# Two-layer conditioned encoder with attention, convolution and gated feed-forward

A Trainium2 kernel in Tile, and a series of changes to it. Each change is traced through the code, then its result is given.

The kernel keeps the activations as eight tiles `x[j]` of 128 features by 768 tokens, in groups of 512 and 256 tokens, and runs two layers on them: a mixer with attention and a convolution branch, then a gated feed-forward part. Projections use float32r weights and activations split into hi and lo parts, with three TensorE matmuls per product that accumulate in `ps` banks. A Python clock model decides the order of emission: `tick` advances it, `due` holds delayed steps, and the attention, convolution and `token_sums` generators are stepped between matmuls. Tile gives slots by tag (`act`, `sp`, `PT`, `G`, `ps`, `raw` and others) and adds the semaphores for the dependencies it sees in emission order. The keys in `done`, `wait`, forced calls and in places only the modelled delays keep a reader's emission behind its writer's.

## The inputs

The reference program's inputs, by name, type and shape:

~~~text
x_prompt: float32 [1, 512, 1024]
x_sample: float32 [1, 256, 1024]
c_prompt: float32 [1, 1024]
c_sample: float32 [1, 1024]
rel_bias: float32 [32, 8]
norm1_g: float32 [2, 1024]
norm2_g: float32 [2, 1024]
w_ada: float32 [2, 1024, 6144]
b_ada: float32 [2, 6144]
w_in: float32 [2, 1024, 2560]
q_norm_g: float32 [2, 64]
k_norm_g: float32 [2, 64]
conv_dw_w: float32 [2, 31, 512]
conv_dw_b: float32 [2, 512]
conv_ln_g: float32 [2, 512]
conv_ln_b: float32 [2, 512]
w_out: float32 [2, 1024, 1024]
w_up: float32 [2, 1024, 5632]
ffn_dw_w: float32 [2, 3, 2816]
w_down: float32 [2, 2816, 1024]
~~~

## The kernel

This version passes the check below. Parts that the changes do not touch are left out, as marked.

~~~python
import heapq
import math
from contextlib import ExitStack
import numpy as np
import concourse.bass as bass
import concourse.tile as tile
from concourse import mybir
from concourse._compat import with_exitstack
from concourse.masks import make_identity
F32 = mybir.dt.float32
F32R = mybir.dt.float32r
AF = mybir.ActivationFunctionType
ALU = mybir.AluOpType
PSUM = bass.MemoryType.PSUM
P = 128
D = 1024
NT = 768
S0, S1 = 512, 256
GROUPS = ((0, S0), (S0, S1))
L = 2
KD = D // P
HD = 64
NH = 8
DFF = 2816
NF = DFF // P
TAPS = 31
PAD = TAPS // 2
OFF1 = S0 + PAD
UPW = NT + 3 * PAD
ACW = NT + PAD
EPS = 1e-6
BIG = 1e30
CHUNKS = (4, 4, 4, 4, 2, 4)
RAW = 5
ACT = 28
EARLY = 3.0
NEAR = 0.8
HALF = NT // 2
SEVEN = (NF + 1, 6)
SUMS_FROM = (NF, 1)
SUMS_RATE = (0.6, 0.75)
AR = 2
PAIRS = 4
ADA_MIX = (2, 20)
ADA_FFN = (2, 56)
RATES = (0.7, 0.7, 0.5, 0.8)
GAPS = (0.9, 0.9, 0.6)
AT_DELAY = (0.5, 2.5, 2.2, 2.0)
LN_DELAY = (1.6, 2.0, 1.6, 1.0)
QK_DELAY = (3.0, 2.5)
TILE_GAP = (0.8, 0.5)
SUM_DELAY = (1.0, 8.0)
SQ_DELAY = (0.0, 1.0)
LIVE = 5
NORM_ACT = True
class Times:
    def __init__(self):
        self.free = {}
        self.ready = {}
    def of(self, *aps):
        return max([self.ready.get(a.tensor.name, 0.0) for a in aps] or [0.0])
def _width(a):
    return math.prod(list(a.shape)[1:])
class Engine:
    def __init__(self, times, engine, name):
        self.t, self.e, self.name = times, engine, name
        times.free[name] = 0.0
    def cost(self, op, out, ins, kw):
        n = max(_width(out), max([_width(a) for a in ins] or [0]) if op == "tensor_reduce" else 0)
        space = any(a.space == PSUM for a in ins)
        if self.name == "DVE":
# ... lines 72 to 80 left out
    def __getattr__(self, op):
        f = getattr(self.e, op)
        def call(*args, par=1, **kw):
            named = [kw[k] for k in ("out", "accum_out") if isinstance(kw.get(k), bass.AP)]
            ins = [a for k, a in kw.items() if isinstance(a, bass.AP) and k not in ("out", "accum_out")]
            plain = [a for a in args if isinstance(a, bass.AP)]
            outs = named if "out" in kw else plain[:1] + named
            ins += plain if "out" in kw else plain[1:]
            r = f(*args, **kw)
            t = self.t
            start = max(t.free[self.name], t.free["PE"] - EARLY if self.name != "PE" else 0.0, t.of(*ins))
            if self.name == "PE":
                if op == "transpose":
                    d, late = 0.109, 0.2
                else:
                    m = args[2] if len(args) > 2 else kw["rhs"]
                    n = _width(m)
                    d = (n * 0.4336 + 7 if m.dtype == F32R else max(n * 1.7, 200)) / 1e3 / par
                    late = 0.2
                t.free["PE"] = start + d
                end = start + d + late
            else:
                end = t.free[self.name] = start + self.cost(op, outs[0], ins, kw)
                end += 0.06
            for o in outs:
# ... lines 106 to 109 left out
def encoder(ctx: ExitStack, tc: tile.TileContext, xT, cT, rel_bias, onehot, nlog, wada, wadaT, wada_g2, bada,
# ... lines 111 to 114 left out
    V, S, G = (Engine(times, e, n) for e, n in ((nc.vector, "DVE"), (nc.scalar, "ACT"), (nc.gpsimd, "POOL")))
    pool = lambda name, bufs, **k: ctx.enter_context(tc.tile_pool(name=name, bufs=bufs, **k))
# ... lines 117 to 124 left out
    def at(name):
        return act.tile([P, NT], F32R, tag="act", name=name)
    def af(name):
        return act.tile([P, NT], F32, tag="act", name=name)
    def wide(name, w, kind=F32):
        return act.tile([P, w], kind, tag="wide", name=name, bufs=5)
    def bank(name):
        return psum.tile([P, 512], F32, tag="ps", name=name)
    busy = [0]
    def tmp(name, held=True):
        busy[0] += held
        return att.tile([P, 512], F32, tag="sp", name=name, bufs=6)
    def st(name, n):
        return small.tile([P, n], F32, tag=f"s{n}", name=name)
    clock = [0.0]
    times.free["PE"] = 0.0
    seq = [0]
    due = []
    near = [0.0]
    done = set()
    demand = {}
    side = {"gen": None, "gap": 1.0, "acc": 0.0}
    conv_bg = {"gen": None, "rate": 0.0, "acc": 0.0}
    def after(dt, fn):
        seq[0] += 1
        heapq.heappush(due, (clock[0] + dt, seq[0], fn))
    def task(fn, *aps):
        state = []
        def run():
            if not state:
                state.append(1)
                fn()
        after(max(times.of(*aps) - clock[0], 0.0), run)
        return run
    def run_due():
        while due and due[0][0] <= clock[0] + near[0]:
            heapq.heappop(due)[2]()
    def conv_step(force=False):
        if conv_bg["gen"] is not None and (force or conv_bg["acc"] >= 0.86):
            conv_bg["acc"] -= 0.86
            if next(conv_bg["gen"], 0) == 0:
                conv_bg["gen"] = None
    def side_step():
        if side["gen"] is not None and next(side["gen"], 0) == 0:
            side["gen"] = None
    def tick(dt, main=True):
        clock[0] += dt
        times.free["PE"] = clock[0]
        run_due()
        if main:
            feed()
        if conv_bg["gen"] is not None:
            conv_bg["acc"] = min(conv_bg["acc"] + dt * conv_bg["rate"], 2.0)
            conv_step()
        if main and side["gen"] is not None:
            side["acc"] = min(side["acc"] + dt, 1.5 * side["gap"])
            if side["acc"] >= side["gap"]:
                side["acc"] -= side["gap"]
                side_step()
    def wait(*keys):
        for key in keys:
            while key not in done:
                if key in demand:
                    demand.pop(key)()
                elif due:
                    t, _, fn = heapq.heappop(due)
                    clock[0] = max(clock[0], t)
                    fn()
                elif side["gen"] is not None:
                    side_step()
                elif conv_bg["gen"] is not None:
                    conv_step(True)
                else:
                    raise RuntimeError(f"nothing left to emit for {key}")
    ident = const.tile([P, P], F32, name="ident")
    make_identity(nc, ident)
    ones = const.tile([P, 1], F32, name="ones")
    V.memset(ones, 1.0)
    mhalf = const.tile([P, 16], F32, name="mhalf")
    V.memset(mhalf, -0.5)
    sel = const.tile([P, 2], F32, name="sel")
    V.memset(sel, 0.0)
    for j in range(4):
        for g in range(2):
            V.tensor_copy(sel[32 * j:32 * j + 32, g:g + 1], ident[32 * j:32 * j + 32, 32 * j + g:32 * j + g + 1])
    def load_const(name, src):
        t = const.tile(list(src.shape), F32, name=name)
        nc.sync.dma_start(t, src)
        return t
    c_sb = load_const("c_sb", cT)
    sc = const.tile([P, KD, 32], F32, name="sc")
    V.memset(sc, 0.0)
    S.activation(sc[:, :, 0:2], c_sb, AF.Silu)
    bada_sb = load_const("bada_sb", bada)
    ng_sb = load_const("ng_sb", norm_g)
    qkg_sb = load_const("qkg_sb", qk_g)
    x = [const.tile([P, NT], F32, name=f"x{j}") for j in range(KD)]
    for j in range(KD):
        nc.sync.dma_start(x[j], xT[:, j, :])
    stream = []
    def ada_items(l, kind, js):
        return [("a", l, kind, j, q) for j in js for q in range(2)]
    def layer_items(l):
        mix = [w_in[l, u] for u in range(20)]
        mix += [w_out[l, u] for u in range(8)]
        ff, u0, f = [], 0, 0
        pend, later = 0, []
        for n, nk in enumerate(CHUNKS):
            hold = nk if n == len(CHUNKS) - 1 else 1
            for i in range(nk):
                ups = [w_up[l, 2 * f], w_up[l, 2 * f + 1]]
                if f < SEVEN[l]:
                    ff += [("w", a) for a in ups]
                else:
                    ff += [("A", ups[0]), ("G", ups[1]), ("S", None)] + later + [("B", None), ("R", None)]
                    later = []
                f += 1
                if i == hold - 1:
                    later = [("w", w_down[l, u0 + q]) for q in range(pend)]
                    u0 += pend
                if f <= SEVEN[l] or n == len(CHUNKS) - 1 and i == nk - 1:
                    ff += later
                    later = []
            pend = nk
        ff += [("w", w_down[l, u0 + q]) for q in range(pend)]
        return [("w", a) for a in mix], ff
    def spread(items, extra, first, last):
        out, n = [], 0
        for i, it in enumerate(items):
            out.append(it)
            while n < len(extra) and i >= first + n * (last - first) / len(extra):
                out.append(extra[n])
                n += 1
        return out
    for l in range(L):
# ... lines 260 to 267 left out
        stream += mix + ff
    def source(it):
        if it[0] == "a":
            return wada[it[3] + KD * (it[2] == 2), it[4]]
# ... lines 272 to 278 left out
    def load_ahead(most=RAW):
        while len(loaded) < len(stream):
            it = stream[len(loaded)]
            sums = any(a[0] in "AGSBR" for a in stream[state["item"]:len(loaded) + 1])
            if it[0] in "SBR":
                loaded.append(None)
                continue
            if state["raws"] >= min(most, RAW - sums):
                return
            r = wraw.tile([P, 8 * P], F32, tag="raw", name=f"raw{len(loaded)}")
            nc.sync.dma_start(r, source(it))
            loaded.append(r)
            state["raws"] += 1
    mod = [const.tile([P, 48, 2], F32, name=f"mod{l}") for l in range(L)]
    A = [const.tile([P, 2, KD, 2], F32, name=f"A{l}") for l in range(L)]
    opened = {}
    def ada_rows(ps, w, k0):
        for k in range(w.shape[1]):
            c = 32 * ((k0 + k) % 4)
            nc.tensor.matmul(ps[c:c + 32, :256], sc[:, k0 + k, :], w[:, k, :],
                             start=(k0 + k < 4), stop=(k0 + k >= 4), tile_position=(0, c))
        clock[0] += 0.13 * w.shape[1]
    def ada_columns(l, kind, j, ps):
        r = small.tile([P, 256], F32, tag="ar", name=f"ar{l}{kind}{j}", bufs=AR)
        S.activation(r, ps[:, :256], AF.Copy)
        def second():
            p2 = bank(f"adb{l}{kind}{j}")
            cols = (8 + j, j) if kind == 0 else (32 + j, 24 + j) if kind == 1 else (16 + 2 * j, 17 + 2 * j)
            for i, c in enumerate(cols):
                nc.tensor.matmul(p2[:, 2 * i:2 * i + 2], r[:, i * P:(i + 1) * P], sel, start=True, stop=True)
            for i, c in enumerate(cols):
                V.tensor_scalar_add(mod[l][:, c, :], p2[:, 2 * i:2 * i + 2], bada_sb[:, l, c:c + 1])
            if kind < 2:
                V.tensor_scalar(A[l][:, kind, j, :], mod[l][:, cols[0], :], 1.0, ng_sb[:, l, kind, j:j + 1],
                                        op0=ALU.add, op1=ALU.mult)
            clock[0] += 0.4
            done.add(("mod", l, kind, j))
        after(0.8, second)
# ... lines 317 to 324 left out
    def condition_rows():
        for g in range(2):
            t = rows[g] = att.tile([P, 1024], F32, tag="PT", name=f"cr{g}", bufs=3)
# ... lines 328 to 332 left out
        rows["out"] = att.tile([P, 1024], F32, tag="PT", name="cro", bufs=3)
# ... lines 334 to 350 left out
    def consume():
# ... lines 352 to 365 left out
        else:
# ... lines 367 to 369 left out
            if it[0] == "B":
                state["live"] -= 1
                held["b"] = True
                hi, lo = (whl.tile([P, 4 * P], F32R, tag=f"{c}b", name=f"w{c}{n}", bufs=1) for c in "hl")
            else:
                hi = whl.tile([P, 8 * P], F32R, tag="hi", name=f"wh{n}")
                lo = whl.tile([P, 8 * P], F32R, tag="lo", name=f"wl{n}")
            {"w": whole, "A": first_block, "S": sums, "B": last_block, "R": differences}[it[0]](n, r, hi, lo)
            ready.append((hi, lo, n))
            if it[0] != "w" or n >= 3:
                return
        state["raws"] -= 1
        load_ahead()
    open_low = set()
    low_of = {}
    def whole(n, r, hi, lo, freed=1):
        S.activation(hi, r, AF.Copy)
        if n < 3:
            (G if n < 2 else V).tensor_tensor(lo, r, hi.bitcast(F32), op=ALU.subtract)
        else:
            def low():
                if n in open_low:
                    open_low.remove(n)
                    S.activation(lo, r, AF.Copy, scale=-1.0)
                    nc.gpsimd.dma_start(out=lo, in_=r, accum_op=ALU.add)
                    state["raws"] -= freed
                    load_ahead()
            open_low.add(n)
            low_of[n] = low
            after(0.8, low)
    def in_turn(n, steps):
        left = list(steps)
        def go():
            if left:
                left.pop(0)[0]()
                if left:
                    after(max(times.of(*left[0][1]) - clock[0], 0.0), go)
        def force():
            while left:
                left.pop(0)[0]()
        low_of[n] = force
        go()
    def split(hi, lo, r):
        return [(lambda: S.activation(hi, r, AF.Copy), (r,)), (lambda: V.tensor_tensor(lo, r, hi.bitcast(F32), op=ALU.subtract), (hi,))]
    def first_block(n, r, hi, lo):
        held["a"] = r
        in_turn(n, split(hi, lo, r))
    def sums(n, r, hi, lo):
        a, g = held["a"], held["g"]
        s = held["s"] = wraw.tile([P, 8 * P], F32, tag="raw", name=f"sum{n}")
        state["raws"] += 1
        def add():
            V.tensor_tensor(s[:, :512], g[:, :512], g[:, 512:], op=ALU.add)
            V.tensor_tensor(s[:, 512:], s[:, :512], a[:, :512], op=ALU.subtract)
        held["sums"] = n
        in_turn(n, [(add, ())] + split(hi, lo, s))
    def last_block(n, r, hi, lo):
        held["last"] = n
        in_turn(n, split(hi[:, :512], lo[:, :512], held["g"][:, 512:]))
    def differences(n, r, hi, lo):
# ... lines 430 to 433 left out
        def add():
            V.tensor_tensor(g[:, :512], a[:, :512], g[:, :512], op=ALU.subtract)
            V.tensor_tensor(g[:, 512:], a[:, 512:], s[:, 512:], op=ALU.subtract)
        def freed():
            V.tensor_tensor(lo, g, hi.bitcast(F32), op=ALU.subtract)
            state["raws"] -= 3
            load_ahead()
# ... lines 441 to 453 left out
    def release(n=1):
        state["live"] -= n
    def kslices(u):
        return [(u[0][:, k * P:(k + 1) * P], u[1][:, k * P:(k + 1) * P]) for k in range(8)]
    def three(ps, wh, wl, xh, xl, first, last):
        nc.tensor.matmul(ps, wl, xh, start=first, stop=False)
        nc.tensor.matmul(ps, wh, xl, start=False, stop=False)
        nc.tensor.matmul(ps, wh, xh, start=False, stop=last)
    def span(g):
        o, w = GROUPS[g]
        return slice(o, o + w)
# ... lines 465 to 477 left out
    def rowcast(r, n, name):
        p = bank(name)
        for i in range(n):
            nc.tensor.transpose(p[:, i * P:(i + 1) * P], r[:, i:i + 1].to_broadcast([P, P]), ident)
        return p
    def rstd(p, n, scale, name):
        v = st(name + "v", 16)
        V.tensor_scalar(v[:, :n], p, scale, EPS, op0=ALU.mult, op1=ALU.add)
        r = st(name + "r", 16)
        G.tensor_tensor(r[:, :n], v[:, :n], mhalf[:, :n], op=ALU.pow)
        return r
    def square_sums(l, h, g, hs):
# ... lines 490 to 493 left out
        def add(j):
            sq = tmp(f"sq{tag}{j}", False)
            S.activation(sq[:, :w], x[j][:, span(g)], AF.Square)
            after(SQ_DELAY[1], lambda: gather(j, sq))
# ... lines 498 to 510 left out
        def cast(r):
            rb = rowcast(r, n, f"nb{tag}")
            clock[0] += 0.11 * n
            for j in range(KD):
                after(0.3 + TILE_GAP[g] * j, lambda j=j: tile_of(j, rb))
        def tile_of(j, rb):
            if hs[j] is None:
                hs[j] = (at(f"h{l}{h}_{j}h"), at(f"h{l}{h}_{j}l"))
            wait(("mod", l, h, j))
            modulate(l, h, j, (g,), hs[j], (rb[:, :w],), G)
        return add
    def modulate(l, h, j, groups, h2, rb, lo_engine):
        parts = []
        for g, r in zip(groups, rb):
            w = GROUPS[g][1]
            t = tmp(f"t{l}{h}{j}{g}", False)[:, :w]
            V.tensor_tensor(t, x[j][:, span(g)], r, op=ALU.mult)
            V.tensor_scalar(t, t, A[l][:, h, j, g:g + 1], mod[l][:, 24 * h + j, g:g + 1], op0=ALU.mult, op1=ALU.add)
            parts.append((t, h2[0][:, span(g)], h2[1][:, span(g)]))
        for t, hi, lo in parts:
            S.activation(hi, t, AF.Copy)
        for t, hi, lo in parts:
            lo_engine.tensor_tensor(lo, t, hi.bitcast(F32), op=ALU.subtract)
        for g in groups:
            done.add(("h", l, h, j, g))
    def accumulate(l, gate, ot, g, ps):
        V.scalar_tensor_tensor(x[ot][:, span(g)], ps, mod[l][:, gate + ot, g:g + 1], x[ot][:, span(g)],
                                       op0=ALU.mult, op1=ALU.add)
    def part(l, gate, xs, name):
        nk = len(xs)
        for q in range(nk):
            u = kslices(unit())
            for i in range(8 // nk):
# ... lines 544 to 548 left out
    def last_part(l, gate, xs, name, nxt, need=None):
        us = []
        for g, (o, w) in enumerate(GROUPS):
            if need:
                wait((need, g))
            add = nxt and square_sums(*nxt[:2], g, nxt[2])
            for ot in range(KD):
                if g == 0 and ot % 2 == 0:
                    us.append(kslices(unit()))
                ps = bank(f"{name}_{ot}{g}")[:, :w]
                for k in range(4):
                    three(ps, *us[ot // 2][4 * (ot % 2) + k], xs[k - 4][0][:, span(g)], xs[k - 4][1][:, span(g)], k == 0, k == 3)
                    tick(3 * (w / 2400 + 0.003))
                accumulate(l, gate, ot, g, ps)
                if nxt:
                    after(SQ_DELAY[0], lambda add=add, ot=ot: add(ot))
                else:
                    nc.sync.dma_start(yT[:, ot, span(g)], x[ot][:, span(g)])
                if g == 1 and ot % 2:
                    release()
    def setup():
# ... lines 570 to 574 left out
        qs = const.tile([P, L], F32, name="qs_sb")
# ... lines 576 to 578 left out
    bt = dram.tile([NH, 1024], F32, name="bt")
    def bias_by_distance():
        rb_sb = const.tile([32, NH], F32, name="rb_sb")
# ... lines 582 to 594 left out
    def bias_table(l, h):
        t = att.tile([P, 896], F32, tag="G", name=f"G{l}_{h}", bufs=3)
        a = bt[h:h + 1, :]
        nc.sync.dma_start(t, bass.AP(tensor=a.tensor, offset=a.offset, ap=[[1, P], [1, 896]]))
        tables.append(t)
    def backward(a):
        (ps, pn), (fs, fn) = a.ap
        return bass.AP(tensor=a.tensor, offset=a.offset + fs * (fn - 1), ap=[[ps, pn], [-fs, fn]])
    def mixer(l, K, hs, nxt):
# ... lines 604 to 647 left out
        def centre(g):
# ... lines 649 to 653 left out
            sq = []
            def one(i):
                if i < 4:
                    z = acc[i][:, o2:o2 + w]
                    V.tensor_tensor(z, z, mb[:, :w], op=ALU.subtract)
                    sq.append(tmp(f"ls{l}{g}{i}", False))
                    S.activation(sq[i][:, :w], z, AF.Square)
                if i > 1:
                    V.tensor_tensor(sq[i - 1][:, :w], sq[i - 2][:, :w], sq[i - 1][:, :w], op=ALU.add)
                if i < 4:
                    after(LN_DELAY[0] * n / 4, lambda: one(i + 1))
                else:
                    after(LN_DELAY[1], lambda: variance(g, sq[3]))
# ... lines 667 to 678 left out
        def scale_shift(g, r):
# ... lines 680 to 686 left out
            zs = [a[:, o2:o2 + w] for a in acc]
            def one(i):
                if i < 4:
                    if cat[4 + i] is None:
                        cat[4 + i] = (at(f"cch{l}{i}"), at(f"ccl{l}{i}"))
                    z = zs[i]
                    V.tensor_tensor(z, z, rb[:, :w], op=ALU.mult)
                    S.activation(z, z, AF.Silu, scale=K["cv"][:, l, 1, i:i + 1], bias=K["cv"][:, l, 2, i:i + 1])
                    S.activation(cat[4 + i][0][:, span(g)], z, AF.Copy)
                if i > 0:
                    hi, lo = cat[3 + i]
                    V.tensor_tensor(lo[:, span(g)], zs[i - 1], hi[:, span(g)].bitcast(F32), op=ALU.subtract)
                if i < 4:
                    after(LN_DELAY[3] * w / S0, lambda: one(i + 1))
                else:
                    done.add(("conv", g))
            one(0)
        def tokens(hh, name, evacuate):
            us = [unit() for _ in range(2)]
            us = [(a.rearrange("p (k n) -> p k n", k=4), b.rearrange("p (k n) -> p k n", k=4)) for a, b in us]
            for pr in range(3):
                ps = bank(f"{name}{l}{hh}{pr}")
                for a in range(2):
                    sl = slice((2 * pr + a) * P, (2 * pr + a + 1) * P)
                    for k in range(KD):
                        three(ps[:, a * 256:(a + 1) * 256], hs[k][0][:, sl], hs[k][1][:, sl],
                              us[k // 4][0][:, k % 4, :], us[k // 4][1][:, k % 4, :], k == 0, k == KD - 1)
                        tick(0.33)
                evacuate(pr, ps)
            release(2)
        def values(hh):
            for hp in (2 * hh, 2 * hh + 1):
                vt[hp] = af(f"v{l}_{hp}")
            def evacuate(pr, ps):
                for i in range(2):
                    S.activation(vt[2 * hh + i][:, pr * 256:(pr + 1) * 256].rearrange("p (a n) -> p a n", a=2),
                                         ps.rearrange("p (a n) -> p a n", a=2)[:, :, i * P:(i + 1) * P], AF.Copy)
            tokens(hh, "v", evacuate)
            done.add(("v", hh))
        def qk(hh, t):
            dst = (qT, kT)[t]
            for hp in (2 * hh, 2 * hh + 1):
                dst[hp] = af(f"{'qk'[t]}T{l}_{hp}")
            gain = K["qs"][:, l:l + 1] if t == 0 else K["qkg"][:, l, 1:2]
            def evacuate(pr, ps):
# ... lines 732 to 735 left out
                def moments():
# ... lines 737 to 740 left out
                    after(QK_DELAY[0], lambda: scale(r))
                def scale(r):
                    qn = tmp(f"hn{tag}")
                    V.tensor_tensor(heads(qn), heads(ps), r[:, :8].unsqueeze(2).to_broadcast([P, 8, HD]), op=ALU.mult)
                    after(QK_DELAY[1], lambda: turn(qn))
                def turn(qn):
                    pt = bank(f"hb{tag}")
                    for a in range(2):
                        for i in range(2):
                            nc.tensor.transpose(pt[:, i * 256 + a * P:i * 256 + (a + 1) * P],
                                                qn[:, a * 256 + i * P:a * 256 + (i + 1) * P], ident)
                    clock[0] += 0.45
                    busy[0] -= 1
                    for i in range(2):
                        S.activation(dst[2 * hh + i][:, pr * 256:(pr + 1) * 256], pt[:, i * 256:(i + 1) * 256],
                                             AF.Copy, scale=gain)
                    if pr == 2:
                        done.add(("qk"[t], hh))
                after(0.6, moments)
            tokens(hh, "qk"[t], evacuate)
        def attention():
            steps = [(hp, g, qh, s, qi) for hp in range(4) for g, (o, w) in enumerate(GROUPS) for qh in range(w // 256)
                     for s in range(2) for qi in range(2)]
            live = [0]
            pts = {}
            for n in range(3):
                bias_table(l, n)
            base = len(tables) - 3
            last = {}
            for n, (hp, g, qh, s, qi) in enumerate(steps):
                last[2 * hp + s] = n
            def start(n):
                hp, g, qh, s, qi = steps[n]
                o, w = GROUPS[g]
                i = 2 * qh + qi
                nk = w // P
                tag = f"{l}{hp}{g}{i}{s}"
                ps = bank(f"s{tag}")
                nc.tensor.matmul(ps[:, :w], qT[hp][64 * s:64 * s + 64, o + i * P:o + (i + 1) * P],
                                 kT[hp][64 * s:64 * s + 64, o:o + w], start=True, stop=True)
                hold = {}
                nm = st(f"nm{tag}", 1)
                den = small.tile([P, 1], F32, tag="den", name=f"den{tag}")
                def soft():
                    sp = hold["sp"] = tmp(f"sp{tag}")
                    B = tables[base + 2 * hp + s]
                    c0 = 384 - P * i
                    V.tensor_tensor_reduce(out=sp[:, :w], in0=ps[:, :w], in1=backward(B[:, 896 - c0 - w:896 - c0]),
                                                   op0=ALU.add, op1=ALU.min, scale=1.0, scalar=3e38, accum_out=nm)
                    S.activation(sp[:, :w], sp[:, :w], AF.Exp, scale=-1.0, bias=nm, accum_out=den)
                    if last[2 * hp + s] == n and 2 * hp + s + 3 < NH:
                        bias_table(l, 2 * hp + s + 3)
                    after(AT_DELAY[1], normal)
                def normal():
                    sp = hold["sp"]
                    V.reciprocal(den, den)
                    if NORM_ACT:
                        S.activation(sp[:, :w], sp[:, :w], AF.Copy, scale=den)
                    else:
                        V.tensor_scalar_mul(sp[:, :w], sp[:, :w], den)
                    after(AT_DELAY[2], turn)
                def turn():
                    sp = hold["sp"]
                    busy[0] -= 1
                    if qi == 0:
                        pts[hp, g, qh, s] = att.tile([P, 4, 256], F32, tag="PT", name=f"PT{tag}", bufs=3)
                    PT = pts[hp, g, qh, s]
                    pt = bank(f"tp{tag}")
                    for kt in range(nk):
                        nc.tensor.transpose(pt[:, kt * P:(kt + 1) * P], sp[:, kt * P:(kt + 1) * P], ident)
                    S.activation(PT[:, :nk, qi * P:(qi + 1) * P], pt[:, :w].rearrange("p (k q) -> p k q", k=nk), AF.Copy)
                    clock[0] += 0.11 * nk
                    live[0] -= 1
                    if s == 1 and qi == 1:
                        after(AT_DELAY[3], values_)
                def values_():
                    po = bank(f"o{tag}")
                    for kt in range(nk):
                        for s_ in range(2):
                            nc.tensor.matmul(po[64 * s_:64 * s_ + 64, :256],
                                             vt[hp][:, o + kt * P:o + (kt + 1) * P][:, HD * s_:HD * s_ + HD],
                                             pts[hp, g, qh, s_][:, kt, :], start=(kt == 0), stop=(kt == nk - 1), skip_group_check=True)
                    clock[0] += 0.45 * nk
                    if cat[hp] is None:
                        cat[hp] = (at(f"cah{l}{hp}"), at(f"cal{l}{hp}"))
                    hi, lo = cat[hp]
                    sl = slice(o + qh * 256, o + (qh + 1) * 256)
                    S.activation(hi[:, sl], po[:, :256], AF.Copy)
                    V.tensor_tensor(lo[:, sl], po[:, :256], hi[:, sl].bitcast(F32), op=ALU.subtract)
                    if g == 1:
                        done.add(("att", hp))
                live[0] += 1
                tick(0.86 * w / 512, False)
                after(AT_DELAY[0], soft)
            for n, (hp, g, qh, s, qi) in enumerate(steps):
                while not {("q", hp // 2), ("k", hp // 2), ("v", (hp - 1) // 2 if hp else 0)} <= done or live[0] >= LIVE or busy[0] > 3:
                    yield 1
                start(n)
                yield 1
        for k in list(done):
            if k[0] in ("up", "q", "k", "v", "att", "conv"):
                done.discard(k)
        conv_bg["gen"] = conv_taps()
        conv_bg["rate"] = RATES[0]
        if l == 0:
            us = [kslices(ready.pop(0)[:2]) for _ in range(3)]
            ada_first(1)
            r = [[bank(f"c0_{i}{g}")[:, :w] for g, (o, w) in enumerate(GROUPS)] for i in range(3)]
            for k in range(KD):
                if k + 2 < KD:
# ... lines 851 to 889 left out
        side["gap"] = GAPS[2]
        wait(("att", 0), ("att", 1))
        part(l, 16, cat[0:2], f"pa{l}")
        wait(("att", 2), ("att", 3))
        conv_bg["rate"] = RATES[3]
        part(l, 16, cat[2:4], f"pb{l}")
        wait(("conv", 0))
        last_part(l, 16, cat, f"pc{l}", nxt, "conv")
    def ffn(l, K, hs, nxt):
# ... lines 899 to 913 left out
        blocks = {}
        def column(k, c):
            sl = slice(c * HALF, (c + 1) * HALF)
            return hs[k][0][:, sl], hs[k][1][:, sl]
        def token_sums():
            def home(i):
                if i < 5:
                    return wide(f"ts{l}_{i}", NT, F32R)
                if i < 8:
                    return att.tile([P, NT], F32R, tag="G", name=f"ts{l}_{i}", bufs=3)
                if i < 11:
                    return att.tile([P, NT], F32R, tag="PT", name=f"ts{l}_{i}", bufs=3)
                return None
            def keep(i, k, t):
                b = home(4 * i + k)
                if b is None:
                    hi, lo = (att.tile([P, 512], F32R, tag="sp", name=f"ts{l}_{c}", bufs=6)[:, :HALF] for c in "hl")
                else:
                    hi, lo = b[:, :HALF], b[:, HALF:]
                blocks[i, k] = (hi, lo)
                S.activation(hi, t, AF.Copy)
                V.tensor_tensor(lo, t, hi.bitcast(F32), op=ALU.subtract)
            def minus(p, q, name):
                t, u = (tmp(f"{c}{name}", False)[:, :HALF] for c in "tu")
                V.tensor_tensor(t, p[0].bitcast(F32), q[0].bitcast(F32), op=ALU.subtract)
                yield 1
                V.tensor_tensor(u, p[1].bitcast(F32), q[1].bitcast(F32), op=ALU.subtract)
                yield 1
                V.tensor_tensor(t, t, u, op=ALU.add)
                yield 1
                return t
            for k in range(4):
                t = yield from minus(column(k, 1), column(k, 0), f"s1{l}{k}")
                keep(0, k, t)
                yield 1
                p = column(k + 4, 1)
                u = tmp(f"s2{l}{k}", False)[:, :HALF]
                V.tensor_tensor(u, p[0].bitcast(F32), t, op=ALU.subtract)
                yield 1
                V.tensor_tensor(u, u, p[1].bitcast(F32), op=ALU.add)
                yield 1
                keep(1, k, u)
                yield 1
            while any(it[0] == "d" for it in stream[state["item"]:]):
                yield 1
            for k in range(4):
                t = yield from minus(column(k + 4, 1), column(k, 1), f"s3{l}{k}")
                keep(2, k, t)
                yield 1
        def last_sums(k=0):
            t, u = (tmp(f"{c}4{l}{k}", False)[:, :HALF] for c in "tu")
            p, q, to = column(k + 4, 0), blocks[1, k], column(k, 1)
            V.tensor_tensor(t, p[0].bitcast(F32), q[0].bitcast(F32), op=ALU.subtract)
            V.tensor_tensor(u, p[1].bitcast(F32), q[1].bitcast(F32), op=ALU.subtract)
            V.tensor_tensor(t, t, u, op=ALU.add)
            def high():
                S.activation(to[0], t, AF.Copy)
                waiting.append(task(low, to[0]))
            def low():
                V.tensor_tensor(to[1], t, to[0].bitcast(F32), op=ALU.subtract)
                if k < 3:
                    last_sums(k + 1)
            waiting.append(task(high, t))
        def seven(f):
            tag = f"{l}_{f}"
            def add(ps, u, half, xs, first):
                for k in range(4):
                    b = slice((4 * half + k) * P, (4 * half + k + 1) * P)
                    for m, (p, q) in enumerate(((1, 0), (0, 1), (0, 0))):
                        nc.tensor.matmul(ps, u[p][:, b], xs[k][q], start=first and k == 0 and m == 0, stop=k == 3 and m == 2,
                                         skip_group_check=True)
                    tick(3 * (HALF / 2400 + 0.003))
            b11, b21, b22 = ([column(k + 4 * i, c) for k in range(4)] for i, c in ((0, 0), (1, 0), (1, 1)))
            t1, t2, t3 = ([blocks[i, k] for k in range(4)] for i in range(3))
            t4 = [column(k, 1) for k in range(4)]
            left, right = slice(0, HALF), slice(HALF, NT)
            w0, w1, w2 = (K["fw"][:, l, f, t:t + 1] for t in range(3))
            zs = []
            o = {}
            def into(to, bank_, plus):
                if plus is None:
                    S.activation(to, bank_, AF.Copy)
                else:
                    V.tensor_tensor(to, bank_, plus, op=ALU.add)
# ... lines 998 to 1009 left out
            def gelu(g):
                S.activation(o["gz", g], o["gz", g], AF.Gelu_apprx_tanh)
            tail = []
            def chain(name, fn, *aps):
                tail.append(task(fn, *aps))
            def settle():
                while tail:
                    tail.pop(0)()
            def times_gelu():
                settle()
                for g, (c, w) in enumerate(GROUPS):
                    V.tensor_tensor(o["av"][:, c:c + w], o["av"][:, c:c + w], o["gz", g], op=ALU.mult)
# ... lines 1022 to 1026 left out
            def written(*names):
                for n in names:
                    times.ready[o[n].tensor.name] = clock[0] + 0.25
# ... lines 1030 to 1048 left out
            def fourth():
# ... lines 1050 to 1053 left out
                o["b"], o["r"] = unit(), unit()
                add(o["x"], o["r"], 0, t3, False)
                written("x")
                o["gv"] = af(f"gv{tag}")
                def both():
                    into(o["gv"][:, left], o["x"], None)
                    o["c22"] = task(lambda: into(o["gv"][:, right], o["z"], o["gv"][:, left]), o["gv"])
                o["s3"] = task(both, o["x"])
            def fifth():
                while waiting:
                    waiting.pop(0)()
                o["c11"]()
                add(o["y"], o["b"], 0, t4, True)
                held["b"] = False
                written("y")
                o["s3"]()
                o["c22"]()
                o["c21"] = task(lambda: into(o["gv"][:, left], o["y"], o["gv"][:, left]), o["y"])
            def sixth():
                o["c22"]()
                add(o["z"], o["r"], 1, b22, False)
                release()
                written("z")
# ... lines 1077 to 1079 left out
                o["c12"] = task(lambda: into(o["av"][:, right], o["z"], o["av"][:, right]), o["z"])
            def last():
                o["c12"]()
                def one():
                    times_gelu()
                    o["e2"] = task(ends, o["av"])
# ... lines 1086 to 1093 left out
        hid = []
        waiting = []
        def finish(n, i, last):
            nonlocal pend, hid
            nk = CHUNKS[n]
            if i == (nk if n == len(CHUNKS) - 1 else 1) - 1 and pend:
                part(l, 40, [h() for h in pend], f"pd{l}_{n}")
            hid.append(last)
            if i == nk - 1:
                pend, hid = hid, []
        before = None
        for n, nk in enumerate(CHUNKS):
            for i in range(nk):
                if f == SEVEN[l]:
                    while conv_bg["gen"] is not None:
                        conv_step(True)
                    near[0] = NEAR
                if f == SUMS_FROM[l]:
                    conv_bg.update(gen=token_sums(), rate=SUMS_RATE[l], acc=0.0)
                if f >= SEVEN[l]:
                    step = seven(f)
                    step[0]()
                    if before:
                        before[2][4]()
                    step[1]()
                    if f == SEVEN[l]:
                        last_sums()
                    if before:
                        before[2][5]()
                    step[2]()
                    if before:
                        before[2][6]()
                        finish(*before[:2], before[2][7])
# ... lines 1127 to 1130 left out
                else:
# ... lines 1132 to 1140 left out
                    pair = hidden(f, a, g)
                    finish(n, i, lambda pair=pair: pair)
                f += 1
        if before:
            before[2][4]()
            before[2][5]()
            before[2][6]()
            finish(*before[:2], before[2][7])
        near[0] = 0.0
        last_part(l, 40, [h() for h in pend], f"pe{l}", nxt)
    first = []
    def load_first(n):
        while len(first) < min(KD, n):
            j = len(first)
            parts = []
            for q, (k0, k1) in enumerate(((0, 3), (3, 6), (6, 8))):
                t = af(f"ad0{j}{q}").rearrange("p (k n) -> p k n", k=3)
                nc.sync.dma_start(t[:, :k1 - k0, :], wada0[j, k0:k1].rearrange("k p n -> p k n"))
                parts.append((t[:, :k1 - k0, :], k0))
            first.append(parts)
    def ada_first(j):
        load_first(j + 5)
        ps = bank(f"ada00{j}")
        for t, k0 in first[j]:
            ada_rows(ps, t, k0)
        ada_columns(0, 0, j, ps)
    load_first(1)
    load_ahead(3)
    load_first(5)
    load_ahead()
    hs = [None] * KD
    def first_norm():
        sq = None
        for j in range(KD):
            t = af(f"sq{j}")
            S.activation(t, x[j], AF.Square)
            if sq is not None:
                V.tensor_tensor(t, sq, t, op=ALU.add)
            sq = t
        p = bank("ns00")
        for i in range(6):
            nc.tensor.matmul(p[:, i:i + 1], sq[:, i * P:(i + 1) * P], ones, start=True, stop=True)
        r = rstd(p[:, :6], 6, 1.0 / D, "n00")
        ada_first(0)
        rb = af("rb0")
        for g, (o, w) in enumerate(GROUPS):
            pb = rowcast(r[:, 4 * g:4 * g + w // P], w // P, f"nb00{g}")
            V.tensor_copy(rb[:, span(g)], pb[:, :w])
        return rb
    def first_tile(j, rb):
        wait(("mod", 0, 0, j))
        hs[j] = (at(f"h00_{j}h"), at(f"h00_{j}l"))
        modulate(0, 0, j, range(2), hs[j], [rb[:, span(g)] for g in range(2)], V)
    rb0 = first_norm()
    consume()
# ... lines 1196 to 1198 left out
    K = setup()
# ... lines 1200 to 1215 left out
def _distance_constants():
# ... lines 1217 to 1223 left out
    return onehot, np.ascontiguousarray(np.broadcast_to(nlog, (NH, 1024)))
def _tiles(w, nk, nn):
    l, k, n = w.shape
    w = w.reshape(l, k // (P * nk), nk, P, n // nn, nn)
    return np.ascontiguousarray(w.transpose(0, 4, 1, 3, 2, 5)).reshape(l, n // nn, k // (P * nk), P, nk * nn)
# ... lines 1229 to 1277 left out
def kernel(**inputs):
# ... lines 1279 to 1282 left out
    for name, a in _layout(inputs).items():
        arrays[f"in_{name}"] = a
        args.append(nc.dram_tensor(f"in_{name}", a.shape, mybir.dt.from_np(a.dtype), kind="ExternalInput").ap())
    args.append(nc.dram_tensor("out_y", (P, KD, NT), F32, kind="ExternalOutput").ap())
# ... lines 1287 to 1292 left out
~~~

## The check

Each version is built for the chip and then run in the instruction-level simulator with its race detector on. The run must end, and the outputs must be finite and agree with the reference within bounds. A version can fail by a data race (a PSUM bank conflict among them), a semaphore race, a deadlock, NaN or inf, wrong values, a read of memory that it has not written, or a refusal by the build. The simulator fills memory that was never written with NaN and refuses most reads of bytes that still belong to an earlier tile. Tile gives a tile its slot at its first write; tiles of one tag take their slots in the order in which the code first writes them, while other ready work may be reordered; a deadlock over slots is found when the kernel is built.

## Change 1, to the kernel above

~~~diff
--- before.py
+++ after.py
@@ -44,15 +44,19 @@
 ADA_MIX = (2, 20)
 ADA_FFN = (2, 56)
 RATES = (0.7, 0.7, 0.5, 0.8)
-GAPS = (0.9, 0.9, 0.6)
+GAPS = (1.2, 1.2, 0.8)
 AT_DELAY = (0.5, 2.5, 2.2, 2.0)
 LN_DELAY = (1.6, 2.0, 1.6, 1.0)
 QK_DELAY = (3.0, 2.5)
 TILE_GAP = (0.8, 0.5)
-SUM_DELAY = (1.0, 8.0)
+SUM_DELAY = (1.0, 6.0)
 SQ_DELAY = (0.0, 1.0)
-LIVE = 5
+LIVE = 4
 NORM_ACT = True
+TABLES = 3
+PTS = 3
+AT_STEP = 0.6
+BUSY = 3
 class Times:
     def __init__(self):
         self.free = {}
@@ -525,7 +529,10 @@
             w = GROUPS[g][1]
             t = tmp(f"t{l}{h}{j}{g}", False)[:, :w]
             V.tensor_tensor(t, x[j][:, span(g)], r, op=ALU.mult)
-            V.tensor_scalar(t, t, A[l][:, h, j, g:g + 1], mod[l][:, 24 * h + j, g:g + 1], op0=ALU.mult, op1=ALU.add)
+            if lo_engine is G and j % 2 == 1:
+                S.activation(t, t, AF.Identity, scale=A[l][:, h, j, g:g + 1], bias=mod[l][:, 24 * h + j, g:g + 1])
+            else:
+                V.tensor_scalar(t, t, A[l][:, h, j, g:g + 1], mod[l][:, 24 * h + j, g:g + 1], op0=ALU.mult, op1=ALU.add)
             parts.append((t, h2[0][:, span(g)], h2[1][:, span(g)]))
         for t, hi, lo in parts:
             S.activation(hi, t, AF.Copy)
@@ -759,25 +766,36 @@
                 after(0.6, moments)
             tokens(hh, "qk"[t], evacuate)
         def attention():
-            steps = [(hp, g, qh, s, qi) for hp in range(4) for g, (o, w) in enumerate(GROUPS) for qh in range(w // 256)
-                     for s in range(2) for qi in range(2)]
+            steps = [(hp, g, qh, qi) for hp in range(4) for g, (o, w) in enumerate(GROUPS) for qh in range(w // 256)
+                     for qi in range(2)]
             live = [0]
             pts = {}
-            for n in range(3):
+            for n in range(TABLES):
                 bias_table(l, n)
-            base = len(tables) - 3
+            base = len(tables) - TABLES
             last = {}
-            for n, (hp, g, qh, s, qi) in enumerate(steps):
-                last[2 * hp + s] = n
+            for n, (hp, g, qh, qi) in enumerate(steps):
+                last[hp] = n
             def start(n):
-                hp, g, qh, s, qi = steps[n]
+                hp, g, qh, qi = steps[n]
+                o, w = GROUPS[g]
+                i = 2 * qh + qi
+                nk = w // P
+                tag = f"{l}{hp}{g}{i}"
+                banks = [bank(f"s{tag}{s}") for s in range(2)]
+                for s in range(2):
+                    nc.tensor.matmul(banks[s][:, :w], qT[hp][64 * s:64 * s + 64, o + i * P:o + (i + 1) * P],
+                                     kT[hp][64 * s:64 * s + 64, o:o + w], start=True, stop=True)
+                for s in range(2):
+                    live[0] += 1
+                    one(n, s, banks[s])
+                tick(0.9 * w / 512, False)
+            def one(n, s, ps):
+                hp, g, qh, qi = steps[n]
                 o, w = GROUPS[g]
                 i = 2 * qh + qi
                 nk = w // P
                 tag = f"{l}{hp}{g}{i}{s}"
-                ps = bank(f"s{tag}")
-                nc.tensor.matmul(ps[:, :w], qT[hp][64 * s:64 * s + 64, o + i * P:o + (i + 1) * P],
-                                 kT[hp][64 * s:64 * s + 64, o:o + w], start=True, stop=True)
                 hold = {}
                 nm = st(f"nm{tag}", 1)
                 den = small.tile([P, 1], F32, tag="den", name=f"den{tag}")
@@ -788,8 +806,8 @@
                     V.tensor_tensor_reduce(out=sp[:, :w], in0=ps[:, :w], in1=backward(B[:, 896 - c0 - w:896 - c0]),
                                                    op0=ALU.add, op1=ALU.min, scale=1.0, scalar=3e38, accum_out=nm)
                     S.activation(sp[:, :w], sp[:, :w], AF.Exp, scale=-1.0, bias=nm, accum_out=den)
-                    if last[2 * hp + s] == n and 2 * hp + s + 3 < NH:
-                        bias_table(l, 2 * hp + s + 3)
+                    if last[hp] == n and 2 * hp + s + TABLES < NH:
+                        bias_table(l, 2 * hp + s + TABLES)
                     after(AT_DELAY[1], normal)
                 def normal():
                     sp = hold["sp"]
@@ -803,7 +821,7 @@
                     sp = hold["sp"]
                     busy[0] -= 1
                     if qi == 0:
-                        pts[hp, g, qh, s] = att.tile([P, 4, 256], F32, tag="PT", name=f"PT{tag}", bufs=3)
+                        pts[hp, g, qh, s] = att.tile([P, 4, 256], F32, tag="PT", name=f"PT{tag}", bufs=PTS)
                     PT = pts[hp, g, qh, s]
                     pt = bank(f"tp{tag}")
                     for kt in range(nk):
@@ -814,6 +832,9 @@
                     if s == 1 and qi == 1:
                         after(AT_DELAY[3], values_)
                 def values_():
+                    if ("v", hp // 2) not in done:
+                        after(0.8, values_)
+                        return
                     po = bank(f"o{tag}")
                     for kt in range(nk):
                         for s_ in range(2):
@@ -829,11 +850,9 @@
                     V.tensor_tensor(lo[:, sl], po[:, :256], hi[:, sl].bitcast(F32), op=ALU.subtract)
                     if g == 1:
                         done.add(("att", hp))
-                live[0] += 1
-                tick(0.86 * w / 512, False)
-                after(AT_DELAY[0], soft)
-            for n, (hp, g, qh, s, qi) in enumerate(steps):
-                while not {("q", hp // 2), ("k", hp // 2), ("v", (hp - 1) // 2 if hp else 0)} <= done or live[0] >= LIVE or busy[0] > 3:
+                after(AT_DELAY[0] + AT_STEP * s, soft)
+            for n, (hp, g, qh, qi) in enumerate(steps):
+                while not {("q", hp // 2), ("k", hp // 2), ("v", 0 if hp == 2 and g == qh == 0 else hp // 2)} <= done or live[0] + 2 > LIVE or busy[0] > BUSY:
                     yield 1
                 start(n)
                 yield 1
~~~

Attention now starts both heads of a pair in one step, puts values_ back until its v half is done, and moves some of modulate's scaling to ScalarE. Two things are to be checked: whether the three PT slots come free in first-write order while values_ is put back, and whether each bias_table load into a G slot follows the last soft that reads the table it replaces.

Each (hp, g, qh) block first-writes two PT tiles in `turn`, s = 0 and then s = 1, and one `values_` reads both. It is put back only while ("v", hp // 2) is missing. The gate `("v", 0 if hp == 2 and g == qh == 0 else hp // 2)` lets only block (2, 0, 0) start that early. Once ("v", 1) is added, its `values_`, if put back, is due within 0.8, while the next block's first `turn` comes at least 0.5 + 2.5 + 2.2 = 5.2 after its start. No other block is put back, and each `values_` reads only its own block's tiles. So two waiting tiles leave the three slots in order, and `vt[hp]` is complete when read.

Table 2 * hp + s is read only by that head's softs, which fall due in step order. `last[hp]` names the last of six steps, and `bias_table` stands after its `tensor_tensor_reduce`. Loads 3 to 7 follow the last reads of heads 0 to 4, s = 0 at 0.5 and s = 1 at 1.1. Three tables are live at most, and `base + 2 * hp + s` stays the right index.

Verdict: it passes the check.

Result: the version passed the check.

## Change 2, to the kernel above

~~~diff
--- before.py
+++ after.py
@@ -88,7 +88,7 @@
             ins += plain if "out" in kw else plain[1:]
             r = f(*args, **kw)
             t = self.t
-            start = max(t.free[self.name], t.free["PE"] - EARLY if self.name != "PE" else 0.0, t.of(*ins))
+            start = max(t.free[self.name], t.free["PE"] + (0.2 if any(a.space == PSUM and a.tensor.name not in t.ready for a in ins) else -EARLY), t.of(*ins))
             if self.name == "PE":
                 if op == "transpose":
                     d, late = 0.109, 0.2
@@ -224,8 +224,11 @@
     stream = []
     def ada_items(l, kind, js):
         return [("a", l, kind, j, q) for j in js for q in range(2)]
+    FIRST = [[], []]
     def layer_items(l):
         mix = [w_in[l, u] for u in range(20)]
+        if l:
+            FIRST[l] += mix[:2]
         mix += [w_out[l, u] for u in range(8)]
         ff, u0, f = [], 0, 0
         pend, later = 0, []
@@ -233,6 +236,8 @@
             hold = nk if n == len(CHUNKS) - 1 else 1
             for i in range(nk):
                 ups = [w_up[l, 2 * f], w_up[l, 2 * f + 1]]
+                if f == 0:
+                    FIRST[l] += ups
                 if f < SEVEN[l]:
                     ff += [("w", a) for a in ups]
                 else:
@@ -381,12 +386,21 @@
         state["raws"] -= 1
         load_ahead()
     open_low = set()
+    def back(freed):
+        state["raws"] -= freed
+        load_ahead()
+    units_of = [sum(it[0] not in "adG" for it in stream[:i]) for i in range(len(stream))]
+    firsts = [(i, l) for l in range(L) for i, it in enumerate(stream) if it[0] == "w" and any(it[1] is a for a in FIRST[l])]
+    early_low = {3, 4} | {units_of[i] for i, l in firsts}
     low_of = {}
     def whole(n, r, hi, lo, freed=1):
         S.activation(hi, r, AF.Copy)
         if n < 3:
             (G if n < 2 else V).tensor_tensor(lo, r, hi.bitcast(F32), op=ALU.subtract)
         else:
+            if n in early_low:
+                in_turn(n, [(lambda: V.tensor_tensor(lo, r, hi.bitcast(F32), op=ALU.subtract), (hi,)), (lambda: back(freed), ())])
+                return
             def low():
                 if n in open_low:
                     open_low.remove(n)
~~~

It computes the low part of selected weight units with a VectorE subtraction through in_turn instead of the accumulating DMA, and adjusts the engine time model for PSUM inputs. Two things are to be checked: whether units_of numbers the units as consume numbers n, and whether back returns each raw slot exactly once, after the subtraction that reads r has been emitted.

`units_of[i]` counts the items before i whose kind is not in "adG", and `early_low` holds such counts beside 3 and 4. In `whole` the set only picks one of two ways to the same value. One is `r` minus `hi` on VectorE. The other is a ScalarE copy of `r` with `scale=-1.0`, to which a DMA adds `r`. A count that named another unit would only send that unit the other way. The numbering therefore reaches no value.

`in_turn` calls `go` at once, which runs the subtraction and queues itself with delay 0, because `back` names no operands. `go` and `force` pop from one list `left`, so `back(freed)` runs once, after the subtraction, with `freed` equal to 1. The `return` skips `low` and its decrement. The decrement in `consume` lies behind `if it[0] != "w" or n >= 3: return`, and this branch is reached only for n of 3 or more. Each raw is returned once.

In `__getattr__` the real call `r = f(*args, **kw)` precedes the new `start`, which is a modelled time. Through `times.of` it can shift when a `task` or `in_turn` step falls due; the forced calls still run such a step before its reader.

Verdict: it passes the check.

Result: the version passed the check.

## Change 3, to the kernel above

~~~diff
--- before.py
+++ after.py
@@ -211,7 +211,11 @@
         t = const.tile(list(src.shape), F32, name=name)
         nc.sync.dma_start(t, src)
         return t
-    c_sb = load_const("c_sb", cT)
+    x = [const.tile([P, NT], F32, name=f"x{j}") for j in range(KD)]
+    c_sb = const.tile(list(cT.shape), F32, name="c_sb")
+    nc.scalar.dma_start(c_sb, cT)
+    for j in range(KD):
+        (nc.scalar if j % 2 else nc.sync).dma_start(x[j], xT[:, j, :])
     sc = const.tile([P, KD, 32], F32, name="sc")
     V.memset(sc, 0.0)
     S.activation(sc[:, :, 0:2], c_sb, AF.Silu)
@@ -1164,8 +1168,18 @@
         for t, k0 in first[j]:
             ada_rows(ps, t, k0)
         ada_columns(0, 0, j, ps)
+    def keep_active(n):
+        p = bank(f"idle{len(idle)}")
+        idle.append(p)
+        for _ in range(n):
+            nc.tensor.matmul(p[:, :P], ident, ident, start=True, stop=True)
+    idle = []
+    keep_active(36)
     load_first(1)
     load_ahead(3)
+    bada_sb = load_const("bada_sb", bada)
+    ng_sb = load_const("ng_sb", norm_g)
+    qkg_sb = load_const("qkg_sb", qk_g)
     load_first(5)
     load_ahead()
     hs = [None] * KD
@@ -1182,10 +1196,12 @@
             nc.tensor.matmul(p[:, i:i + 1], sq[:, i * P:(i + 1) * P], ones, start=True, stop=True)
         r = rstd(p[:, :6], 6, 1.0 / D, "n00")
         ada_first(0)
+        keep_active(4)
         rb = af("rb0")
         for g, (o, w) in enumerate(GROUPS):
             pb = rowcast(r[:, 4 * g:4 * g + w // P], w // P, f"nb00{g}")
             V.tensor_copy(rb[:, span(g)], pb[:, :w])
+        keep_active(6)
         return rb
     def first_tile(j, rb):
         wait(("mod", 0, 0, j))
~~~

It loads c_sb over nc.scalar, adds earlier loads of x over two queues, adds later loads of bada_sb, ng_sb and qkg_sb, and issues idle matmuls through keep_active. Two things are to be checked: whether each ps bank that keep_active writes and nothing reads gives its slot back, and whether the x, bada_sb, ng_sb and qkg_sb tiles, created at two places, get slots and every reader a loaded tile.

`keep_active` takes one `ps` bank per call and writes `p[:, :P]` with 36, 4 or 6 matmuls, all with `start=True`. Their only input is `ident`, which `make_identity` writes earlier. Tile's release of a tile depends on its accessors, and these matmuls are the only ones; the list `idle` keeps a Python handle and is no accessor. Each bank is free after its last matmul, so no later `ps` tile waits for a reader that never comes.

`x`, `bada_sb`, `ng_sb` and `qkg_sb` are each made twice under the same names. The first tile's only accessor is its load, so its slot returns when that load completes, and the second load waits for that. The Trainium skill's page "DMA: Bandwidth & Descriptors" says that only a completion semaphore orders two DMAs, and Tile supplies that wait. The second `x` list is bound and loaded before `first_norm` reads it. The `second` that `ada_columns` queues looks up `bada_sb` and `ng_sb` only when it runs, after `ada_first(0)` and so after their second loads. `c_sb` is loaded once, before the Silu that reads it. Every reader depends on a load of its own tile.

Verdict: it passes the check.

Result: the version passed the check.
